# A change to a kernel

A Trainium2 kernel in Tile. Each change is traced through the code before it is run; then its result is given, and at the end why.

## The inputs

From the reference program:

~~~python
D_MODEL = 2048
BATCH = 1
SEQ = 256
DEPTH = 2
GRID_W = 64
CTX_LEN = 256
N_EVEN = (DEPTH + 1) // 2
N_ODD = DEPTH // 2
EPS = 1e-6
HY_WIDTH = D_MODEL // 2
HY_ORDER = 2
HY_SHORT = 3
HY_BANDS = 16
HY_EMB = 2 * HY_BANDS + 1
HY_FFN = 64
HY_TARGET = 1e-2
HY_FAST_PCT = 0.3
HY_SLOW_PCT = 1.5
S5_WIDTH = D_MODEL // 2
S5_GROUP = 16
S5_GROUPS = S5_WIDTH // S5_GROUP
S5_STATE = 64
S5_DT_MIN = 1e-3
S5_DT_MAX = 1e-1
EVEN_IN = (HY_ORDER + 2) * HY_WIDTH + 2 * S5_WIDTH
EVEN_MIX = HY_WIDTH + S5_WIDTH
DA_HEAD = 64
DA_HEADS = D_MODEL // (2 * DA_HEAD)
DA_QK = DA_HEADS * 2 * DA_HEAD
DA_V = DA_HEADS * 2 * DA_HEAD
ODD_IN = 2 * DA_QK + 2 * DA_V
Q_BLOCK = 128
ROPE_BASE = 10000.0
kernel_name = 'hybrid_hyena_s5_diffattn_dit'
~~~

The reference program's inputs, by name, type and shape:

~~~text
x: float32 [1, 256, 2048]
c: float32 [1, 2048]
ctx: float32 [1, 256, 2048]
c_ctx: float32 [2048]
mod_w: float32 [2, 2048, 6144]
mod_b: float32 [2, 6144]
norm_w: float32 [2, 2048]
ev_in_w: float32 [1, 2048, 6144]
ev_out_w: float32 [1, 2048, 2048]
hy_conv_w: float32 [1, 3, 3072]
hy_conv_b: float32 [1, 3072]
hy_w1: float32 [1, 33, 64]
hy_b1: float32 [1, 64]
hy_w2: float32 [1, 64, 64]
hy_b2: float32 [1, 64]
hy_w3: float32 [1, 64, 4096]
hy_b3: float32 [1, 4096]
hy_freq: float32 [1, 2, 64]
hy_skip: float32 [1, 2, 1024]
s5_a_re: float32 [1, 2, 64, 64]
s5_a_im: float32 [1, 2, 64, 64]
s5_log_dt: float32 [1, 2, 64]
s5_b_re: float32 [1, 2, 64, 64, 16]
s5_b_im: float32 [1, 2, 64, 64, 16]
s5_c_re: float32 [1, 2, 64, 16, 64]
s5_c_im: float32 [1, 2, 64, 16, 64]
s5_d: float32 [1, 1024]
s5_glu_w: float32 [1, 1024, 1024]
s5_glu_b: float32 [1, 1024]
od_in_w: float32 [1, 2048, 8192]
od_out_w: float32 [1, 2048, 2048]
da_q_norm: float32 [1, 64]
da_k_norm: float32 [1, 64]
da_lq1: float32 [1, 64]
da_lk1: float32 [1, 64]
da_lq2: float32 [1, 64]
da_lk2: float32 [1, 64]
da_subln: float32 [1, 128]
~~~

## The kernel

This version passes the check below. Parts that the changes do not touch are left out, as marked.

~~~python
import math
from contextlib import ExitStack, nullcontext
import numpy as np
import concourse.bass as bass
import concourse.tile as tile
from concourse import mybir
from concourse._compat import with_exitstack
F32 = mybir.dt.float32
F32R = mybir.dt.float32r
I32 = mybir.dt.int32
AF = mybir.ActivationFunctionType
ALU = mybir.AluOpType
MULT, ADD, SUB = ALU.mult, ALU.add, ALU.subtract
D = 2048
N = 256
EPS = 1e-6
LAM_INIT = 0.8 - 0.6 * math.exp(-0.3)
INV2PI = 0.15915494309189535
PI_A, PI_B, PI_C = 6.28125, 1.9350051879882812e-3, 3.0199159819567528e-7
LOG2E = 1.4426950408889634
LN2A, LN2B = 0.693359375, -2.12194440054690583e-4
MAGIC = 12582912.0
PI_LO = 3.1415925
def split12(x):
    x = np.asarray(x, np.float64)
    m, e = np.frexp(x)
    hi = np.ldexp(np.rint(m * 4096.0), e - 12)
    return np.stack([hi, x - hi], axis=1).astype(np.float32)
def constants():
# ... lines 30 to 61 left out
    return {
        "pick": pick,
        "ident": np.eye(128, dtype=np.float32),
        "dft": np.ascontiguousarray(dft, np.float32),
        "idft": np.ascontiguousarray(idft, np.float32),
# ... lines 67 to 70 left out
class K:
    def __init__(self, tc, pool, psum):
        self.tc, self.nc, self.pools, self.psum, self.n = tc, tc.nc, [pool], psum, 0
    def t(self, shape, tag, dt=F32, bufs=1):
        self.n += 1
        return self.pools[-1].tile(list(shape), dt, name=f"{tag}_{self.n}", tag=tag, bufs=bufs)
    def m(self, shape, tag, dt=F32, bufs=1):
        self.n += 1
        return self.pools[0].tile(list(shape), dt, name=f"{tag}_{self.n}", tag=tag, bufs=bufs)
    def e(self, shape, tag, dt=F32, bufs=1):
        self.n += 1
        return self.pools[1].tile(list(shape), dt, name=f"{tag}_{self.n}", tag=tag, bufs=bufs)
    def bank(self, tag, shape=(128, 512)):
        self.n += 1
        return self.psum.tile(list(shape), F32, name=f"ps_{tag}_{self.n}", tag=tag,
                              bufs=2)
def mm3(nc, out, lhs, rhs, start, stop):
    (lh, ll), (rh, rl) = lhs, rhs
    nc.tensor.matmul(out, lh, rh, start=start, stop=False)
    nc.tensor.matmul(out, lh, rl, start=False, stop=False)
    nc.tensor.matmul(out, ll, rh, start=False, stop=stop)
def reduce_angle(k, x, shape, tag):
    v = k.nc.vector
    n = k.t(shape, tag + "_n")
    v.tensor_scalar(n, x, INV2PI, MAGIC, op0=MULT, op1=ADD)
    v.tensor_scalar(n, n, MAGIC, None, op0=SUB)
    for c in (PI_A, PI_B, PI_C):
        v.scalar_tensor_tensor(x, n, -c, x, op0=MULT, op1=ADD)
    v.tensor_scalar(x, x, PI_LO, -PI_LO, op0=ALU.min, op1=ALU.max)
def horner(v, o, x, cs):
    v.tensor_scalar(o, x, cs[-1], 1.0, op0=MULT, op1=ADD)
    for c in cs[-2::-1]:
        v.tensor_tensor(o, o, x, op=MULT)
        v.tensor_scalar(o, o, c, 1.0, op0=MULT, op1=ADD)
# ... lines 105 to 117 left out
def rsqrt(k, x, shape, tag):
    v = k.nc.vector
    y, t = k.t(shape, tag + "y", bufs=2), k.t(shape, tag + "t", bufs=2)
    k.nc.scalar.activation(t, x, AF.Sqrt)
    v.reciprocal(y, t)
    v.tensor_tensor(t, y, y, op=MULT)
    v.tensor_tensor(t, t, x, op=MULT)
    v.tensor_scalar(t, t, -0.5, 1.5, op0=MULT, op1=ADD)
    v.tensor_tensor(y, y, t, op=MULT)
    return y
def rsqrt_bits(k, x, shape, tag):
    v = k.nc.vector
    y, t = k.t(shape, tag + "y", bufs=2), k.t(shape, tag + "t", bufs=2)
    v.tensor_scalar(y.bitcast(I32), x.bitcast(I32), -0.5, 1597463007.0, op0=MULT, op1=ADD)
    for _ in range(3):
        v.scalar_tensor_tensor(t, y, -0.5, y, op0=MULT, op1=MULT)
        v.tensor_tensor(t, t, x, op=MULT)
        v.scalar_tensor_tensor(y, t, 1.5, y, op0=ADD, op1=MULT)
    return y
def pair(k, src, shape, th, tl, bufs, pool=None):
    f = pool or k.t
    hi = f(shape, th, F32R, bufs)
    lo = f(shape, tl, F32R, bufs)
    k.nc.scalar.copy(hi, src)
    k.nc.vector.tensor_tensor(lo, src, hi.bitcast(F32), op=SUB)
    return hi, lo
def weights(k, src, shape, first=True):
    with k.tc.high_priority() if first else nullcontext():
        raw = k.m(shape, "raw", bufs=RAW)
        k.nc.sync.dma_start(raw, src)
        return pair(k, raw, shape, "whi", "wlo", SPL, k.m)
RAW, SPL = 3, 3
STEPS_E, STEPS_H, HF = 0.75, 0.5, 2
GW = 2
E0 = 5
CUTS = (17, 23, 33, 35, 39)
SU0 = 0
BLOCKS, AHEAD = (512, 512, 512, 512), 2
TB = 2
GT = 3
QT, WT = 4, 2
def s5_params(k, A, ident, P, LS, bscr, cscr):
    nc = k.nc
    v = nc.vector
    S = [128, 64]
# ... lines 163 to 175 left out
    for i in range(4):
        nc.tensor.transpose(b[:, i * 128:(i + 1) * 128], o[:, i], ident)
    PT = k.t([128, 4, 64], "s5pt")
    bv = b.rearrange("q (i a h c) -> q i a h c", i=4, a=16, h=2)
# ... lines 180 to 204 left out
    L = k.t([128, 2, 9, 64], "s5L")
# ... lines 206 to 228 left out
    def powers(o0, n, a):
        xr, xi = L[:, 0, 1:1 + n], L[:, 1, 1:1 + n]
        yr, yi = (L[:, r, a][:, None, :].to_broadcast([128, n, 64]) for r in range(2))
        zr, zi, w = L[:, 0, o0:o0 + n], L[:, 1, o0:o0 + n], u1[:, :n]
        v.tensor_tensor(zr, xr, yr, op=MULT)
        v.tensor_tensor(w, xi, yi, op=MULT)
        v.tensor_tensor(zr, zr, w, op=SUB)
        v.tensor_tensor(zi, xr, yi, op=MULT)
        v.tensor_tensor(w, xi, yr, op=MULT)
        v.tensor_tensor(zi, zi, w, op=ADD)
# ... lines 239 to 242 left out
    for n in range(9):
        for d in range(2):
            v.tensor_copy(P[:, d, :, :, :, n if d else 8 - n], Lg[:, :, n, d].rearrange("q r (t g) -> q t r g", g=4))
    v.tensor_copy(LS[:, 0], L[:, 0, 8][:, None, :].to_broadcast([128, 2, 64]))
    v.tensor_copy(LS[:, 1, 0], L[:, 1, 8])
    v.tensor_scalar(LS[:, 1, 1], L[:, 1, 8], -1.0, None, op0=MULT)
    for r, nm in enumerate(("s5_c_re", "s5_c_im")):
        CT = k.t([128, 16, 64], "s5C", bufs=2)
# ... lines 251 to 253 left out
        for q4 in range(4):
            b = k.bank("wk")
            for j in range(4):
                nc.tensor.transpose(b[:, j * 128:(j + 1) * 128], Cn[:, q4 * 4 + j].rearrange("q u p -> q (u p)"), ident)
            bv = b.rearrange("q (j h c) -> q j h c", j=4, h=2)
            for h in range(2):
                e = nc.scalar.copy if (q4 + h) % 2 else v.tensor_copy
                e(CT[64 * h:64 * h + 64, q4 * 4:q4 * 4 + 4], bv[64 * h:64 * h + 64, :, h])
        nc.sync.dma_start(cscr[:, r * 1024:r * 1024 + 1024], CT.rearrange("p a c -> p (a c)"))
    BT = []
    for r, nm in enumerate(("s5_b_re", "s5_b_im")):
        BT.append(k.t([128, 64, 16], "s5C", bufs=2))
        Bn = k.t([128, 2, 1024], "s5n")
        nc.scalar.dma_start(Bn[:, 0], A[nm][0].rearrange("d g p c -> (d g) (p c)"))
        nc.scalar.copy(Bn[:, 1], Bn[:, 0])
        for c4 in range(4):
            b = k.bank("wk")
            for j in range(4):
                nc.tensor.transpose(b[:, j * 128:(j + 1) * 128],
                                    Bn.rearrange("q u (p c) -> q (u p) c", c=16)[:, :, c4 * 4 + j], ident)
            bv = b.rearrange("q (j a h c) -> q j a h c", j=4, a=16, h=2)
            for h in range(2):
                e = nc.scalar.copy if (c4 + h) % 2 else v.tensor_copy
                e(BT[r][64 * h:64 * h + 64, :, c4 * 4:c4 * 4 + 4].rearrange("q (a c) j -> q j a c", a=16),
                  bv[64 * h:64 * h + 64, :, :, h])
    w = k.t([128, 2, 64, 16], "s5n")
    frb, fib = (f[:, :, None].to_broadcast([128, 64, 16]) for f in (fr, fi))
    v.tensor_tensor(w[:, 0], BT[1], fib, op=MULT)
    v.tensor_tensor(w[:, 1], BT[0], fib, op=MULT)
    v.tensor_tensor(BT[0], BT[0], frb, op=MULT)
    v.tensor_tensor(BT[1], BT[1], frb, op=MULT)
    v.tensor_tensor(BT[0], BT[0], w[:, 0], op=SUB)
    v.tensor_tensor(BT[1], BT[1], w[:, 1], op=ADD)
    for r in range(2):
        nc.sync.dma_start(bscr[:, r * 1024:r * 1024 + 1024], BT[r].rearrange("p a c -> p (a c)"))
def s5_load(k, scr, ct, tag="s5b"):
    x = k.t([128, 2, 2, 4, 16], tag, bufs=2)
    k.nc.sync.dma_start(x.rearrange("p r d g c -> p (r d) (g c)"),
                        scr.rearrange("p (x e y) -> p x e y", x=4, e=8)[:, :, ct])
    return x
def s5_load_twice(k, scr, ct, d):
    x = k.t([128, 2, 2, 4, 16], "s5c", bufs=2)
    b = scr[:, d * 512 + ct * 64:d * 512 + ct * 64 + 64]
    k.nc.sync.dma_start(x.rearrange("p r z g c -> p r z (g c)"),
                        bass.AP(tensor=b.tensor, offset=b.offset, ap=[list(b.ap[0]), [1024, 2], [0, 2], [1, 64]]))
    return x
def s5_load_u(k, uscr, ct):
    U = k.t([128, 8, 64], "s5U", bufs=2)
    b = uscr[ct * 128:ct * 128 + 128]
    k.nc.sync.dma_start(U, bass.AP(tensor=b.tensor, offset=b.offset, ap=[[64, 128], [16 * 512, 8], [1, 64]]))
    return U
def cprod(k, Z, X, Y, n, negate):
    v = k.nc.vector
    t = k.t(list(Z.shape), "s5t", bufs=TB)
    Yr = Y.rearrange("p r g n -> p (r g) n")
    for r, z in enumerate((Z, t)):
        if negate:
            x = X[:, r].rearrange("p z g c -> p (z g) c")[:, :, None, :].to_broadcast([128, 8, n, 16])
            v.tensor_tensor(z.rearrange("p r g n c -> p (r g) n c"), x,
                            Yr[:, :, :, None].to_broadcast([128, 8, n, 16]), op=MULT)
        else:
            x = X[:, r].rearrange("p g c -> p (g c)")[:, None, :, None].to_broadcast([128, 2, 64, n])
            v.tensor_tensor(z.rearrange("p r g c n -> p r (g c) n"), x,
                            Yr[:, :, None, :].to_broadcast([128, 8, 16, n]), op=MULT)
    v.tensor_tensor(Z[:, 0], Z[:, 0], t[:, 1], op=SUB)
    if negate:
        v.scalar_tensor_tensor(Z[:, 1], Z[:, 1], -1.0, t[:, 0], op0=MULT, op1=SUB)
    else:
        v.tensor_tensor(Z[:, 1], Z[:, 1], t[:, 0], op=ADD)
def s5_state_in(k, P, bscr, uscr, ct, hc, W, ident):
    nc = k.nc
    v = nc.vector
    g0 = ct * 4
    B, U = s5_load(k, bscr, ct), s5_load_u(k, uscr, ct)
    for d in range(2):
        H = k.t([128, 2, 4, 16, 8], "s5HG", bufs=4)
        s0 = 1 - d
        cprod(k, H, B[:, :, d], P[:, d, ct, :, :, s0:s0 + 8], 8, False)
        HT = k.t([128, 2, 4, 128], "s5T", bufs=2)
        for r in range(2):
            b = k.bank("tp")
            for j in range(4):
                nc.tensor.transpose(b[:, j * 128:(j + 1) * 128], H[:, r, j].rearrange("p a b -> p (a b)"), ident)
            (nc.vector.tensor_copy if r else nc.scalar.copy)(HT[:, r].rearrange("p a b -> p (a b)"), b)
        wb = k.bank("wk", [128, 2, 4, 64])
        for r in range(2):
            for j in range(4):
                for h in range(2):
                    nc.tensor.matmul(wb[64 * h:64 * h + 64, r, j], HT[:, r, j, 64 * h:64 * h + 64], U[:, h * 4 + j],
                                     start=True, stop=True)
        for r in range(2):
            Wv = W[:, :, d, r, hc * 4:hc * 4 + 4].rearrange("p m g -> p g m")
            if d == 0:
                nc.scalar.copy(Wv[:, :, 1:65], wb[:, r])
            else:
                v.tensor_copy(Wv[:, :, 0:64], wb[:, r])
def s5_scan(k, LS, W, half, eng):
    Lh = k.t([128, 2, 2, 2, 16], "s5Lh")
    for a in range(2):
        for d in range(2):
            eng.tensor_copy(Lh[:, a, d], LS[:, a, :, d * 32 + half * 16:d * 32 + half * 16 + 16])
    def at(sf, sb, twice=False):
        b = W[:, sf]
        dims = ([[0, 2]] if twice else []) + [[(sb - sf) * 64 + 32, 2], [1, 32]]
        return bass.AP(tensor=b.tensor, offset=b.offset, ap=[list(b.ap[0])] + dims)
    eng.memset(W[:, 0, 0], 0.0)
    eng.memset(W[:, 32, 1], 0.0)
    def step(cf, cb, nf, nb):
        t = k.t([128, 2, 2, 32], "s5st", bufs=2)
        eng.tensor_tensor(t, Lh.rearrange("p a d r g -> p a d (r g)"), at(cf, cb, True), op=MULT)
        eng.tensor_tensor(t[:, 0], t[:, 0], at(nf, nb), op=ADD)
        b = t[:, 1]
        swapped = bass.AP(tensor=b.tensor, offset=b.offset + 16, ap=[list(b.ap[0]), [32, 2], [-16, 2], [1, 16]])
        eng.tensor_tensor(at(nf, nb).rearrange("p d (r g) -> p d r g", r=2),
                          t[:, 0].rearrange("p d (r g) -> p d r g", r=2), swapped, op=ADD)
    for j in range(32):
        step(j, 32 - j, j + 1, 31 - j)
    eng.tensor_copy(W[:, 64, 1], W[:, 0, 1])
    for j in range(31):
        step(32 + j, 64 - j, 33 + j, 63 - j)
def s5_direct(k, P, bscr, cscr, uscr, td, ct):
    nc = k.nc
    v = nc.vector
    B, U = s5_load(k, bscr, ct), s5_load_u(k, uscr, ct)
    Gs = []
    kb = k.bank("wk", [128, 2, 128])
    for d in range(2):
        G = k.t([128, 2, 4, 9, 16], "s5HG", bufs=4)
        cprod(k, G, s5_load_twice(k, cscr, ct, d), P[:, d, ct], 9, True)
        Gs.append(G)
        sl = slice(1 - d, 9 - d)
        Bd = k.t([128, 2, 4, 32], "s5Bd", bufs=1)
        nc.gpsimd.memset(Bd, 0.0)
        for h in range(2):
            v.tensor_copy(Bd[64 * h:64 * h + 64, :, :, 16 * h:16 * h + 16], B[64 * h:64 * h + 64, :, d])
        for r in range(2):
            for j in range(4):
                mm = nc.tensor.matmul(kb[32 * j:32 * j + 32, d], Bd[:, r, j], G[:, r, j, sl], start=r == 0, stop=r == 1)
    ks = k.t([128, 15, 16], "s5ks", bufs=1)
    kv = kb.rearrange("q d (e c) -> q d e c", c=16)
    nc.scalar.copy(ks[:, 0:8], kv[:, 0])
    nc.scalar.copy(ks[:, 8:15], kv[:, 1, 1:8])
    v.tensor_tensor(ks[:, 7], ks[:, 7], kv[:, 1, 0], op=ADD)
    b = ks[:, 0]
    nc.sync.dma_start(td, bass.AP(tensor=b.tensor, offset=b.offset, ap=[list(b.ap[0]), [16, 8], [1, 128]]))
    T = k.t([128, 8, 128], "s5T", bufs=2)
    nc.sync.dma_start(T, bass.AP(tensor=td.tensor, offset=td.offset, ap=[[128, 128], [16 * 1024, 8], [1, 128]]))
    return (U, Gs, T), mm
def s5_out(k, U, Gs, T, hc, W, ident2, behind):
    nc = k.nc
    yb = [k.bank(t, [128, 4, 128]) for t in ("wk", "tp")]
    half = [slice(0, 64), slice(64, 128)]
    with k.tc.issue_after(behind.ins):
        for j in range(4):
            for h in range(2):
                nc.tensor.matmul(yb[h][half[h], j], U[:, h * 4 + j], T[:, j * 2 + h], start=True, stop=False)
            for d in range(2):
                for h in range(2):
                    for r in range(2):
                        nc.tensor.matmul(yb[h][half[r], j], W[half[h], d:d + 64, d, r, hc * 4 + j], Gs[d][half[h], r, j, d:d + 8],
                                         start=d == 0 and r != h, stop=d == 1)
    ys = k.t([128, 2, 8, 4, 16], "s5t", bufs=TB)
    for h in range(2):
        nc.scalar.copy(ys[:, h], yb[h].rearrange("p j (r c) -> p r j c", c=16))
    ob = k.bank("tp", [128, 8, 64])
    for r in range(8):
        for h in range(2):
            nc.tensor.matmul(ob[half[h], 7 - r], ys[:, h, r].rearrange("p a c -> p (a c)"), ident2, start=True, stop=True)
    return ob
@with_exitstack
def hybrid_kernel(ctx: ExitStack, tc: tile.TileContext, A, out):
    nc = tc.nc
    v, act, pe, dma = nc.vector, nc.scalar, nc.tensor, nc.sync
    main = ctx.enter_context(tc.tile_pool(name="main", bufs=1))
    psum = ctx.enter_context(tc.tile_pool(name="psum", bufs=1, space=bass.MemoryType.PSUM))
    dram = ctx.enter_context(tc.tile_pool(name="dram", bufs=1, space=bass.MemoryType.DRAM))
    k = K(tc, main, psum)
    def phase(name):
        class Phase:
            def __enter__(s):
                s.p = tc.tile_pool(name=name, bufs=1)
                k.pools.append(s.p.__enter__())
            def __exit__(s, *a):
                k.pools.pop()
                return s.p.__exit__(*a)
        return Phase()
    uscr = dram.tile([1024, 8, 64], F32, name="uscr")
    bscr = dram.tile([128, 2048], F32, name="bscr")
    cscr = dram.tile([128, 2048], F32, name="cscr")
    kscr = dram.tile([2, 4, 128, 1024], F32, name="kscr")
    mscr = dram.tile([8, 128, 512], F32, name="mscr")
    x1scr = dram.tile([2, 4, 128, 512], F32, name="x1scr")
    gscr = dram.tile([8, 128, 512], F32, name="gscr")
    gates = dram.tile([2, 2, 2048], F32, name="gates")
    td = [dram.tile([128, 8, 128], F32, name=f"td{i}") for i in range(8)]
    ident = k.m([128, 128], "ident")
    act.dma_start(ident, A["ident"])
    pick = k.m([128, 8], "pick")
    act.dma_start(pick, A["pick"])
    ones = k.m([128, 128], "ones")
    v.memset(ones, 1.0)
    even = phase("even")
    even.__enter__()
    P = k.e([128, 2, 8, 2, 4, 9], "s5P")
    LS = k.e([128, 2, 2, 64], "s5LS")
    def columns(name, rows):
        r = sum(n for _, n in rows)
        x = k.e([r, 128], "mrow")
        o = 0
        for src, n in rows:
            act.dma_start(x[o:o + n], src)
            o += n
        b = k.bank("tp")
        pe.transpose(b[:, :r], x, ident[:r, :r])
        c = k.m([128, r], name)
        v.tensor_copy(c, b[:, :r])
        return c
    def r128(ap):
        return ap.rearrange("(r p) -> r p", p=128)
    xa = [(A["ctx"][0], 0), (A["ctx"][0], 128), (A["x"][0], 0), (A["x"][0], 128)]
    def x_tiles():
        x = {}
        for n in range(4):
            for t, (src, r0) in enumerate(xa):
                x[t, n] = k.m([128, 512], "hlo", bufs=16)
                dma.dma_start(x[t, n], src[r0:r0 + 128, n * 512:n * 512 + 512])
        return x
    cc = columns("pk3", [(r128(A["c"][0]), 16), (r128(A["c_ctx"]), 16), (A["da_subln"], 1)])
    pk1 = columns("pk1", [(r128(A["mod_b"][0]), 48), (r128(A["mod_b"][1]), 48), (r128(A["norm_w"][0]), 16),
                          (r128(A["norm_w"][1]), 16)])
    def conditioning():
        t = k.e([128, 16, 32], "cst")
        v.memset(t, 0.0)
        for s in range(2):
            act.activation(t[:, :, s], cc[:, 16 * s:16 * s + 16], AF.Silu)
        return t
    cst = conditioning()
    def quarters(b, kk, w, first=0, last=15):
        for q in range(4):
            pe.matmul(b[32 * q:32 * q + 32, :128], cst[:, kk], w[:, q * 128:q * 128 + 128], start=kk == first, stop=kk == last)
    def modulation(layer, r, m):
        if r == 2:
            gate_rows(layer, m)
            return
        mods[layer, r] = (mod_scale if r else mod_columns)(layer, r, m)
    mods = {}
    def mod_columns(layer, r, m):
        b = k.bank("tp", [128, 4, 128])
        for j in range(4):
            pe.transpose(b[:, j], m[:, j * 128:j * 128 + 128], ident)
        o = k.m([128, 4, 4, 2], f"mod{layer}{r}", bufs=1)
        bias = pk1[:, layer * 48 + r * 16:layer * 48 + r * 16 + 16].rearrange("p (j q) -> p j q", j=4)
        v.tensor_tensor(o, b.rearrange("p j (q s) -> p j q s", q=4)[:, :, :, :2],
                        bias[:, :, :, None].to_broadcast([128, 4, 4, 2]), op=ADD)
        return o.rearrange("p j q s -> p (j q) s")
    def gate_rows(layer, m):
        b = k.bank("tp")
        pe.matmul(b[:8], pick, m, start=True, stop=True)
        g = k.e([8, 512], "mrow" if layer == 0 else "qt", bufs=1 if layer == 0 else QT)
        bias = A["mod_b"][layer, 4096:6144].rearrange("(j q c) -> q j c", j=4, q=4)
        for s in range(2):
            dma.dma_start(g[4 * s:4 * s + 4].rearrange("q (j c) -> q j c", j=4), bias)
        v.tensor_tensor(g, g, b[:8], op=ADD)
        for s in range(2):
            dma.dma_start(gates[layer, s].rearrange("(j q c) -> q j c", j=4, q=4), g[4 * s:4 * s + 4].rearrange("q (j c) -> q j c", j=4))
    def gate(layer, s, n, tag, bufs):
        g = k.t([128, 512], tag, bufs=bufs)
        r = gates[layer, s, n * 512:n * 512 + 512]
        dma.dma_start(g, bass.AP(tensor=r.tensor, offset=r.offset, ap=[[0, 128], [1, 512]]))
        return g
    def mod_scale(layer, r, m):
        sc = mod_columns(layer, r, m)
        nw = pk1[:, 96 + layer * 16:112 + layer * 16][:, :, None].to_broadcast([128, 16, 2])
        v.scalar_tensor_tensor(sc, sc, 1.0, nw, op0=ADD, op1=MULT)
        return sc
    def normalise(ssq, n):
        rs = k.m([128, n], f"rs{n}", bufs=2)
        v.tensor_reduce(rs, ssq, axis=mybir.AxisListType.X, op=ADD)
        v.tensor_scalar(rs, rs, 1.0 / D, EPS, op0=MULT, op1=ADD)
        return rsqrt(k, rs, [128, n], f"rsq{n}")
    def hidden_tile(xn, d, sc, sh, bufs):
        b = k.bank("tp")
        for t in range(4):
            pe.transpose(b[:, t * 128:t * 128 + 128], xn[t, d // 4][:, d % 4 * 128:d % 4 * 128 + 128], ident)
        hf = k.t([128, 512], "hf", bufs=bufs)
        hi = k.m([128, 512], "hhi", F32R, 16)
        lo = k.m([128, 512], "hlo", F32R, 16)
        v.tensor_scalar(hf[:, :256], b[:, :256], sc[:, 1:2], sh[:, 1:2], op0=MULT, op1=ADD)
        act.activation(hf[:, 256:], b[:, 256:], AF.Identity, scale=sc[:, 0:1], bias=sh[:, 0:1])
        act.copy(hi, hf)
        v.tensor_tensor(lo, hf, hi.bitcast(F32), op=SUB)
        return hi, lo
    def halves(src, f, tag):
        x = f([128, 2, 256], tag, F32R, 16)
        act.copy(x[:, 0], src)
        v.tensor_tensor(x[:, 1], src, x[:, 0].bitcast(F32), op=SUB)
        return x[:, 0], x[:, 1]
    def mixed(src):
        hi, lo = pair(k, src, [128, 512], "hhi", "hlo", 16, k.m)
        return [(hi[:, s * 256:s * 256 + 256], lo[:, s * 256:s * 256 + 256]) for s in range(2)]
    def hidden_half(xn, d, sc, sh, s):
        b = k.bank("tp")
        for t in range(2):
            pe.transpose(b[:, t * 128:t * 128 + 128], xn[2 * s + t, d // 4][:, d % 4 * 128:d % 4 * 128 + 128], ident)
        hf = k.t([128, 256], "hf", bufs=2)
        act.activation(hf, b[:, :256], AF.Identity, scale=sc[:, 1 - s:2 - s], bias=sh[:, 1 - s:2 - s])
        return halves(hf, k.e, "h1") if s else halves(hf, k.m, "hhi")
    def cols128(W, col, nk):
        def piece(o):
            return weights(k, W[o * 1024:o * 1024 + 1024, col:col + 128].rearrange("(a p) m -> p a m", p=128), [128, 8, 128])
        for o in range(nk // 8):
            hi, lo = piece(o)
            for a in range(8):
                yield o * 8 + a, hi[:, a], lo[:, a]
    def project(W, col, h, lo_tok=0, n_tok=512, steps=0):
        b = k.bank("acc")
        nk = len(h)
        for kk, hi, lo in cols128(W, col, nk):
            s = slice(lo_tok, lo_tok + n_tok)
            mm3(nc, b[:, :n_tok], (hi, lo), (h[kk][0][:, s], h[kk][1][:, s]), kk == 0, kk == nk - 1)
            if kk % (nk // 2) == 0:
                fill(steps)
        return b
    def rows(W, col, h, toks, bs, k0, k1):
        for o in range(k0, k1, 2):
            hi, lo = weights(k, W[o * 128:o * 128 + 256, col:col + 512].rearrange("(a p) m -> p a m", p=128), [128, 2, 512])
            for b, t in zip(bs, toks):
                for a in range(2):
                    s = slice(t % 2 * 128, t % 2 * 128 + 128)
                    hh, hl = h[o + a][t // 2]
                    mm3(nc, b, (hh[:, s], hl[:, s]), (hi[:, a], lo[:, a]), o + a == 0, o + a == len(h) - 1)
    def project_rows(W, col, h, toks, done):
        bs = [k.bank("acc" if i < 2 else "aux") for i in range(len(toks))]
        rows(W, col, h, toks, bs, 0, len(h))
        for b, t in zip(bs, toks):
            done(t, b)
    def run(g):
        for _ in g:
            pass
    def late():
        steps = [(layer, r, j, i) for layer, r in ((0, 2), (1, 0), (1, 1)) for j in range(4) for i in range(4)]
        def load(layer, r, j, i):
            ws = []
            for z in (2 * i, 2 * i + 1):
                w = k.e([128, 2, 512], "gw", bufs=GW)
                c0 = r * 2048 + j * 512
                dma.dma_start(w, A["mod_w"][layer][z * 256:z * 256 + 256, c0:c0 + 512].rearrange("(a p) m -> p a m", p=128))
                ws += [(2 * z + a, w[:, a]) for a in range(2)]
            return ws
# ... lines 603 to 620 left out
    def fill(n):
        due[0] += n
        while due[0] >= 1:
            due[0] -= 1
            next(rest, None)
# ... lines 626 to 630 left out
    spill = {u: dram.tile([128, 512], F32, name=f"spill_{u[0]}{u[1]}") for u in units}
    def conv(m, b, pt):
        b = b.rearrange("p (s t) -> p s t", s=2)
        w0, w1, w2 = (pk2[:, a * 24 + m:a * 24 + m + 1] for a in range(3))
        act.activation(pt, b, AF.Identity, scale=w1, bias=pk2[:, 72 + m:73 + m])
        v.scalar_tensor_tensor(pt[:, :, 1:], b[:, :, :255], w0, pt[:, :, 1:], op0=MULT, op1=ADD)
        v.scalar_tensor_tensor(pt[:, :, :255], b[:, :, 1:], w2, pt[:, :, :255], op0=MULT, op1=ADD)
    def unit(kind, i, steps):
        b = project(W_in, {"sg": 5120, "hg": 3072, "hp": 0}[kind] + i * 128, h, steps=steps)
        with tc.high_priority():
            o = k.e([128, 512], "out", bufs=2)
            if kind == "hp":
                conv(i, b, o.rearrange("p (s t) -> p s t", s=2))
            else:
                act.activation(o, b, AF.Silu)
            dma.dma_start(spill[kind, i], o)
    with phase("start"):
# ... lines 648 to 651 left out
        w1 = k.t([33, 64], "hyw1")
        w2 = k.t([64, 64], "hyw2")
        act.dma_start(ft, A["featT"])
        act.dma_start(w1, A["hy_w1"][0])
        act.dma_start(w2, A["hy_w2"][0])
        h2 = k.t([65, 256], "h2T")
        v.memset(h2[64:65], 1.0)
        prev = ft
        for i, w in enumerate((w1, w2)):
            b = k.bank("wk")
            pe.matmul(b[:64, :256], w, prev, start=True, stop=True)
            z = k.t([64, 256], "hyz")
            v.tensor_scalar(z, b[:64, :256], sm[:, 2 * i:2 * i + 1], sm[:, 2 * i + 1:2 * i + 2], op0=ADD, op1=MULT)
            reduce_angle(k, z, [64, 256], "hyr")
            dst = z if i == 0 else h2[:64]
            act.activation(dst, z, AF.Sin)
            prev = dst
        h2h, h2l = pair(k, h2, [65, 256], "h2h", "h2l", 1)
        dft = k.t([128, 6, 2, 128], "dft", F32R)
        nc.gpsimd.dma_start(dft, A["dft"])
        blocks, todo, tiles = [], [], {}
        for w in BLOCKS:
            c0 = sum(BLOCKS[:len(blocks)])
            blocks.append((c0, w))
            for r in (1, 0):
                kk = 0
                while kk < 16:
                    n = (2 if kk * w // 512 % 4 == 0 else 1) * 512 // w
                    todo.append((c0, r, kk, n, w))
                    kk += n
        todo.reverse()
        def ensure(mb):
            while todo and sum(w for _, w in tiles.values()) * 4 * 128 < mb * 1048576:
                c0, r, kk, n, w = todo.pop()
                two = n * w == 1024
                t = k.e([128, n, w], "gw", bufs=GW) if two else k.m([128, n, w], "hhi", bufs=16)
                src = A["mod_w"][0][kk * 128:kk * 128 + n * 128, r * 2048 + c0:r * 2048 + c0 + w]
                dma.dma_start(t, src.rearrange("(a p) m -> p a m", p=128))
                for i in range(n):
                    tiles[c0, r, kk + i] = t[:, i], w
        ensure(E0)
        x = x_tiles()
        ssq = k.t([128, 4, 4], "ssq")
        for (t, n), xt in x.items():
            scr = k.t([128, 512], "s5nat")
            act.activation(scr, xt, AF.Square, accum_out=ssq[:, t, n:n + 1])
        rs = normalise(ssq, 4)
        for (t, n), xt in x.items():
            v.tensor_scalar(xt, xt, rs[:, t:t + 1], None, op0=MULT)
        def filters(q):
            dq = k.t([128, 2, 256], "decay")
            act.dma_start(dq, A["decay"][:, :, q * 256:q * 256 + 256].rearrange("e p c -> p e c"))
            for i in range(2):
                w3 = k.t([65, 2, 256], "hyw3", bufs=2)
                c0 = i * 2048 + q * 256
                w3a = A["hy_w3"][0].rearrange("f (i d c) -> f i d c", i=2, d=2)[:, i, :, q * 256:q * 256 + 256]
                act.dma_start(w3[:64], w3a)
                act.dma_start(w3[64:65], A["hy_b3"].rearrange("o (i d c) -> o i d c", i=2, d=2)[:, i, :, q * 256:q * 256 + 256])
                w3h, w3l = pair(k, w3, [65, 2, 256], "hyw3h", "hyw3l", 1)
                hf = k.t([128, 2, 2, 256], "s5C", bufs=2)
                for e in range(2):
                    b = k.bank("wk", [128, 2, 256])
                    es = slice(e * 128, e * 128 + 128)
                    mm3(nc, b, (h2h[:, es], h2l[:, es]), (w3h, w3l), True, True)
                    v.tensor_tensor(hf[:, e], b, dq[:, e][:, None, :].to_broadcast([128, 2, 256]), op=MULT)
                v.memset(hf[0:1, 0, 1], 0.0)
                s, d = (k.t([128, 2, 256], n, bufs=1) for n in ("hys", "hyd"))
                v.tensor_tensor(s, hf[:, :, 0], hf[:, :, 1], op=ADD)
                v.tensor_tensor(d, hf[:, :, 0], hf[:, :, 1], op=SUB)
                act.activation(hf, hf, AF.Abs)
                v.tensor_tensor(hf[:, 0], hf[:, 0], hf[:, 1], op=ADD)
                v.tensor_tensor(hf[:, 0, 0], hf[:, 0, 0], hf[:, 0, 1], op=ADD)
                l1 = k.bank("wk")[:, :256]
                pe.matmul(l1, ones, hf[:, 0, 0], start=True, stop=True)
                il, sk = k.t([128, 256], "hyil"), k.t([128, 256], "hysk")
                v.reciprocal(il, l1)
                sr = A["hy_skip"][0, i, q * 256:q * 256 + 256]
                act.dma_start(sk, bass.AP(tensor=sr.tensor, offset=sr.offset, ap=[[0, 128], [1, 256]]))
                Kt = k.t([128, 4, 256], "s5L", bufs=1)
                for part, src in enumerate((s, d)):
                    sh, sl = pair(k, src, [128, 2, 256], "hysh", "hysl", 2)
                    b = k.bank("wk", [128, 2, 256])
                    for z in range(2):
                        for e in range(2):
                            f = part * 2 + e if z == 0 or e == part else 4 + part
                            mm3(nc, b[:, z], (dft[:, f, 0], dft[:, f, 1]), (sh[:, e], sl[:, e]), e == 0, e == 1)
                    Kp = Kt[:, 2 * part:2 * part + 2]
                    v.tensor_tensor(Kp, b, il[:, None, :].to_broadcast([128, 2, 256]), op=MULT)
                    if part == 0:
                        v.tensor_tensor(Kp, Kp, sk[:, None, :].to_broadcast([128, 2, 256]), op=ADD)
                dma.dma_start(kscr[i, q], Kt.rearrange("p f c -> p (f c)"))
        for q in range(2):
            filters(q)
        su = [k.t([128, 512], "su", bufs=8) for _ in range(8)]
        h = []
        def vectors(c0, w, r):
            b = k.bank("aux")
            for kk in range(16):
                while (c0, r, kk) not in tiles:
                    ensure(sum(w for _, w in tiles.values()) / 2048 + .01)
                quarters(b, kk, tiles[c0, r, kk][0])
                if kk % 4 == 3:
                    next(su_steps, None)
            m = k.e([128, 128], "mrow", bufs=1)
            act.copy(m, b[:, :128])
            b = k.bank("tp")[:, :128]
            pe.transpose(b, m, ident)
            o = k.t([128, 4, 2], f"mc{r}", bufs=2)
            bias = pk1[:, r * 16 + c0 // 128:r * 16 + c0 // 128 + 4]
            v.tensor_tensor(o, b.rearrange("p (q s) -> p q s", q=4)[:, :, :2], bias[:, :, None].to_broadcast([128, 4, 2]), op=ADD)
            return o
        def hidden_block(c0, w):
            d0, nd = c0 // 128, w // 128
            sc, sh = (vectors(c0, w, r) for r in (1, 0))
            nw = pk1[:, 96 + d0:96 + d0 + nd][:, :, None].to_broadcast([128, nd, 2])
            v.scalar_tensor_tensor(sc, sc, 1.0, nw, op0=ADD, op1=MULT)
            ensure((c0 + w) / 64 + AHEAD)
            for d in range(nd):
                h.append(hidden_tile(x, d0 + d, sc[:, d], sh[:, d], HF))
        def s5_inputs(c0, w, first, last):
            nd, nu = w // 128, 1024 // w
            for c in range(0, 8, nu):
                src = W_in[c0:c0 + w, 4096 + c * 128:4096 + (c + nu) * 128]
                hi, lo = weights(k, src.rearrange("(a p) m -> p a m", p=128), [128, nd, nu * 128], c0 > SU0)
                for z in range(nu):
                    ct = c + z
                    b = k.bank("acc")
                    for a in range(nd):
                        ms = slice(z * 128, z * 128 + 128)
                        mm3(nc, b, (hi[:, a, ms], lo[:, a, ms]), h[c0 // 128 + a], a == 0, a == nd - 1)
                    if first:
                        act.copy(su[ct], b)
                    elif not last:
                        v.tensor_tensor(su[ct], su[ct], b, op=ADD)
                    else:
                        u = k.t([128, 8, 64], "hf", bufs=HF)
                        v.tensor_tensor(u, su[ct].rearrange("p (c s) -> p s c", s=8), b.rearrange("p (c s) -> p s c", s=8), op=ADD)
                        dma.dma_start(uscr[ct * 128:ct * 128 + 128], u)
                    yield
        su_steps = iter(())
        for j, bl in enumerate(blocks):
            hidden_block(*bl)
            run(su_steps)
            if j < 2:
                filters(2 + j)
            su_steps = s5_inputs(*bl, j == 0, j == len(blocks) - 1)
        run(su_steps)
        s5_params(k, A, ident, P, LS, bscr, cscr)
        pk2 = columns("pk2", [(A["hy_conv_w"][0].rearrange("j (r p) -> (j r) p", p=128), 72),
                              (r128(A["hy_conv_b"][0]), 24),
                              (r128(A["s5_d"][0]), 8), (r128(A["s5_glu_b"][0]), 8)])
    with phase("s5"):
        ident2 = k.t([128, 64], "ident2")
        v.tensor_tensor(ident2, ident[:, :64], ident[:, 64:], op=ADD)
        def s5_first(half):
            W = k.t([128, 65, 2, 2, 16], "s5W", bufs=2)
            for hc in range(4):
                s5_state_in(k, P, bscr, uscr, half * 4 + hc, hc, W, ident)
            return W
        def direct(ct):
            return s5_direct(k, P, bscr, cscr, uscr, td[ct], ct)
        def s5_second(half, W, now):
            s5_scan(k, LS, W, half, v)
            for hc in range(4):
                ct = half * 4 + hc
                then = direct(ct + 1) if ct < 7 else now
                ob = s5_out(k, *now[0], hc, W, ident2, then[1])
                now = then
                y = k.t([128, 8, 64], "s5y", bufs=1)
                dma.dma_start(y, uscr[ct * 128:ct * 128 + 128])
                v.scalar_tensor_tensor(y, y, pk2[:, 96 + ct:97 + ct], ob, op0=MULT, op1=ADD)
                g = k.t([128, 512], "s5ys", bufs=1)
                act.activation(g.rearrange("p (c s) -> p s c", s=8), y, AF.Gelu_apprx_tanh)
                dma.dma_start(gscr[ct], g)
            return now
        Ws = [s5_first(half) for half in range(2)]
        now = direct(0)
        for half in range(2):
            now = s5_second(half, Ws[half], now)
        for u in units[:CUTS[0]]:
            unit(*u, STEPS_E)
    with phase("hyena"):
        dft = k.t([128, 4, 2, 128], "dft", F32R)
        nc.gpsimd.dma_start(dft, A["dft"][:, :4])
        inv = k.t([128, 4, 2, 128], "idft", F32R)
        nc.gpsimd.dma_start(inv, A["idft"])
        for q in range(4):
            parts = {}
            for j in range(3):
                for c in range(2):
                    pt = k.t([128, 2, 256], "part", bufs=6)
                    dma.dma_start(pt.rearrange("p s t -> p (s t)"), spill["hp", j * 8 + q * 2 + c])
                    parts[j, c] = pt
            def by_time(j):
                for e in range(2):
                    b = k.bank("tp", [128, 2, 2, 128])
                    for s in range(2):
                        for c in range(2):
                            pe.transpose(b[:, s, c], parts[j, c][:, s, e::2], ident)
                    yield b.rearrange("p s c m -> p (s c m)")
            def split(x):
                return pair(k, x, [128, 512], "uh", "ul", 2)
            ut = [split(b) for b in by_time(0)]
            for i in range(2):
                Kt = k.t([128, 4, 256], "hyK", bufs=2)
                dma.dma_start(Kt.rearrange("p f c -> p (f c)"), kscr[i, q])
                U = k.t([128, 4, 2, 256], "hyU")
                for part in range(2):
                    bs = []
                    for e in range(2):
                        b = k.bank("wk")
                        mm3(nc, b, (dft[:, part * 2 + e, 0], dft[:, part * 2 + e, 1]), ut[e], True, True)
                        bs.append(b.rearrange("p (s c) -> p s c", s=2))
                    ev = k.t([128, 2, 256], "hyt", bufs=3)
                    act.copy(ev, bs[0])
                    v.tensor_tensor(U[:, 2 * part], ev, bs[1], op=ADD)
                    if part == 0:
                        v.tensor_tensor(U[:, 1], ev, bs[1], op=SUB)
                    else:
                        v.tensor_tensor(U[:, 3], bs[1], ev, op=SUB)
                ys, ob = [], []
                Kr, Ki = (Kt[:, z:z + 2][:, :, None, :].to_broadcast([128, 2, 2, 256]) for z in (0, 2))
                for r, (Ka, Kb) in enumerate(((Kr, Ki), (Ki, Kr))):
                    y, t = k.t([128, 2, 2, 256], "hyy", bufs=2), k.t([128, 2, 2, 256], "hyz", bufs=2)
                    v.tensor_tensor(y, U[:, :2], Ka, op=MULT)
                    v.tensor_tensor(t, U[:, 2:], Kb, op=MULT)
                    v.tensor_tensor(y, y, t, op=ADD if r else SUB)
                    ys.append(y)
                for e in range(2):
                    t = k.t([128, 2, 2, 256], "hyz", bufs=2)
                    for r in range(2):
                        v.tensor_tensor(t[:, r], ys[r][:, 0], ys[r][:, 1], op=SUB if (r + e) % 2 else ADD)
                    fh, fl = pair(k, t.rearrange("p r s c -> p r (s c)"), [128, 2, 512], "yh", "yl", 2)
                    f = [(fh[:, r], fl[:, r]) for r in range(2)]
                    ob.append(k.bank("wk"))
                    for r in range(2):
                        mm3(nc, ob[e], (inv[:, 2 * r + e, 0], inv[:, 2 * r + e, 1]), f[r], r == 0, r == 1)
                if i == 0:
                    ut = []
                    for e, b in enumerate(by_time(1)):
                        x = k.t([128, 512], "hyt", bufs=3)
                        act.copy(x, b)
                        v.tensor_tensor(x, ob[e], x, op=MULT)
                        ut.append(split(x))
            ob = [[k.t([128, 512], "hyt", bufs=3), x] for x in ob]
            for x, b in ob:
                act.copy(x, b)
            u = []
            for c in range(2):
                b = k.bank("tp", [128, 2, 2, 128])
                for s in range(2):
                    for e in range(2):
                        pe.transpose(b[:, s, e], ob[e][0][:, s * 256 + c * 128:s * 256 + c * 128 + 128], ident)
                y = parts[2, c]
                yv = y.rearrange("p s (m e) -> p s m e", e=2)
                v.tensor_tensor(yv, b.rearrange("p s e m -> p s m e"), yv, op=MULT)
                u.append(y)
            for c in range(2):
                ct = q * 2 + c
                g = k.t([128, 512], "hyt", bufs=3)
                dma.dma_start(g, spill["hg", ct])
                v.tensor_tensor(g, u[c].rearrange("p s t -> p (s t)"), g, op=MULT)
                dma.dma_start(mscr[ct], g)
            for u in units[CUTS[q]:CUTS[q + 1]]:
                unit(*u, STEPS_H)
    with phase("glu"):
        gp, gs = [], []
        for ct in range(8):
            g = k.t([128, 512], "g", bufs=8)
            dma.dma_start(g, gscr[ct])
            gs.append(g)
            gp.append(pair(k, g, [128, 512], "gh", "gl", 8))
        for u in units[CUTS[4]:]:
            unit(*u, STEPS_H)
        run(rest)
        mx = []
        for ct in range(8):
            g = k.t([128, 512], "mixed", bufs=2)
            dma.dma_start(g, mscr[ct])
            mx.append(mixed(g))
        for ct in range(8):
            sg = k.t([128, 512], "sg", bufs=2)
            dma.dma_start(sg, spill["sg", ct])
            b = project(A["s5_glu_w"][0], ct * 128, gp)
            si = k.t([128, 512], "si", bufs=2)
            act.activation(si, b, AF.Sigmoid, bias=pk2[:, 104 + ct:105 + ct])
            v.tensor_tensor(sg, sg, si, op=MULT)
            v.tensor_tensor(sg, sg, gs[ct], op=MULT)
            mx.append(mixed(sg))
    even.__exit__(None, None, None)
    odd = phase("odd")
    odd.__enter__()
    lq = k.e([128, 4, 64], "qt", bufs=QT)
    for i, nm in enumerate(("da_lq1", "da_lq2", "da_lk1", "da_lk2")):
        act.dma_start(lq[:, i], bass.AP(tensor=A[nm].tensor, offset=A[nm].offset, ap=[[0, 128], [1, 64]]))
    v.tensor_tensor(lq[:, 0:2], lq[:, 0:2], lq[:, 2:4], op=MULT)
    ls, le, nlam = k.e([128, 2], "ls"), k.e([128, 2], "le"), k.e([128, 1], "nlam")
# ... lines 949 to 955 left out
    for i, nm in enumerate(("da_q_norm", "da_k_norm")):
        act.dma_start(nw[:, i], bass.AP(tensor=A[nm].tensor, offset=A[nm].offset, ap=[[0, 128], [1, 64]]))
    v.tensor_scalar(nw[:, 0], nw[:, 0], 0.125, None, op0=MULT)
    rope = k.e([128, 2, 2, 64], "qt", bufs=QT)
# ... lines 960 to 969 left out
    def last_gates():
        m = k.t([128, 512], "gsum")
        for j in range(4):
            b = k.bank("aux")
            for kk in range(16):
                w = k.e([128, 512], "qt", bufs=QT)
                dma.dma_start(w, A["mod_w"][1][kk * 128:kk * 128 + 128, 4096 + j * 512:4608 + j * 512])
                quarters(b, kk, w)
                if kk % 4 == 3 and kk < 15:
                    yield
            act.copy(m[:, j * 128:j * 128 + 128], b[:, :128])
# ... lines 981 to 984 left out
    def heads(i, tl, b, dst, t0):
# ... lines 986 to 1009 left out
        for c in range(4):
            pe.transpose(tb[:, c], yf[:, c * 128:c * 128 + 128], ident)
        dst(tb, t0)
    def keys(K):
        def put(tb, t0):
            for m in range(2):
                s, o = slice(64 * m, 64 * m + 64), slice(64 - 64 * m, 128 - 64 * m)
                hi = K[m][s, :, t0:t0 + 128]
                act.copy(hi, tb[s])
                v.tensor_tensor(K[m][o, :, t0:t0 + 128], tb[s], hi.bitcast(F32), op=SUB)
        return put
    def queries(Q):
        def put(tb, t0):
            for m in range(2):
                s, o = slice(64 * m, 64 * m + 64), slice(64 - 64 * m, 128 - 64 * m)
                hi, lo = (Q[m][z][:, :, t0:t0 + 128] for z in range(2))
                for p in (s, o):
                    act.copy(hi[p], tb[s])
                for p in (s, o):
                    v.tensor_tensor(lo[p], tb[s], hi[s].bitcast(F32), op=SUB)
        return put
# ... lines 1031 to 1063 left out
    with phase("attention"):
        hl = [x[1] for x in h]
        om = []
        for c in range(4):
# ... lines 1068 to 1073 left out
            for hd in range(4):
# ... lines 1075 to 1078 left out
                for qt in range(2):
# ... lines 1080 to 1082 left out
                    for m in range(2):
                        b = k.bank("wk")
                        for part in range(2):
                            pe.matmul(b, qT[m][part][:, hd, qt * 128:qt * 128 + 128], kT[m][:, hd], start=part == 0, stop=part == 1)
                        v.tensor_reduce(mx[:, m:m + 1], b, axis=mybir.AxisListType.X, op=ALU.max, negate=True)
                        p = k.t([128, 512], "prob", bufs=4)
                        act.activation(p, b, AF.Exp, bias=mx[:, m:m + 1], accum_out=z[:, m:m + 1])
# ... lines 1090 to 1095 left out
                    for t in range(4):
                        pe.transpose(tb[:, t], ps[0][:, t * 128:t * 128 + 128], ident)
                    act.copy(wT[qt], tb)
                ob = k.bank("tp")
                for qt in range(2):
# ... lines 1101 to 1109 left out
                    v.tensor_scalar(o2, b[:, :128], r, None, op0=MULT)
                    pe.transpose(ob[:, qs], o2, ident)
                o = k.t([128, 256], "og", bufs=2)
                v.scalar_tensor_tensor(o, ob[:, :256], sw, gt, op0=MULT, op1=MULT)
                om.append([None, halves(o, k.m, "hlo")])
                next(rest)
        def residual(n, t, b):
            g, xt = gate(1, 0, n, "prob", 4), k.t([128, 512], "prob", bufs=4)
            dma.dma_start(xt, x1scr[t - 2, n])
            v.tensor_tensor(g, b, g, op=MULT)
            v.tensor_tensor(g, g, xt, op=ADD)
            dma.dma_start(out[0, t * 128 - 256:t * 128 - 128, n * 512:n * 512 + 512], g)
# ... lines 1122 to 1132 left out
_INS = ["x", "c", "ctx", "c_ctx", "mod_w", "mod_b", "norm_w", "ev_in_w", "ev_out_w", "hy_conv_w", "hy_conv_b",
# ... lines 1134 to 1136 left out
def build(nc, inputs):
    arrays, aps = {}, {}
    for name, a in list(inputs.items()) + list(constants().items()):
        a = np.ascontiguousarray(a)
        arrays[f"in_{name}_dram"] = a
        aps[name] = nc.dram_tensor(f"in_{name}_dram", a.shape, mybir.dt.from_np(a.dtype), kind="ExternalInput").ap()
    out = nc.dram_tensor("out_0_dram", (1, N, D), F32, kind="ExternalOutput").ap()
    with tile.TileContext(nc) as tc:
        hybrid_kernel(tc, aps, out)
    return arrays
def kernel(**inputs):
    import concourse.bacc as bacc
    from concourse.bass_utils import run_bass_kernel_spmd
    nc = bacc.Bacc("TRN2", target_bir_lowering=False, num_devices=1)
    arrays = build(nc, {n: inputs[n] for n in _INS})
    r = run_bass_kernel_spmd(nc, [arrays], core_ids=[0])
    return r.results[0]["out_0_dram"]
~~~

## The check

Each version is built for the chip and then run in the instruction-level simulator with its race detector on. The run must end, and the outputs must be finite and agree with the reference within bounds. A version can fail by a data race, a semaphore race, a deadlock, NaN or inf, wrong values, a read of memory that it has not written, or a refusal by the build. The simulator fills memory that was never written with NaN and refuses most reads of bytes that still belong to an earlier tile. Tile gives a tile its slot at its first write; tiles of one tag take their slots in the order in which the code first writes them, while other ready work may be reordered; a deadlock over slots is found when the kernel is built.

## Change 1, to the kernel above

~~~diff
--- before.py
+++ after.py
@@ -406,12 +406,13 @@
     with k.tc.issue_after(behind.ins):
         for j in range(4):
             for h in range(2):
-                nc.tensor.matmul(yb[h][half[h], j], U[:, h * 4 + j], T[:, j * 2 + h], start=True, stop=False)
+                for z in range(2):
+                    nc.tensor.matmul(yb[h][half[z ^ h], j], U[half[z], h * 4 + j], T[half[z], j * 2 + h], start=True, stop=False)
             for d in range(2):
                 for h in range(2):
                     for r in range(2):
                         nc.tensor.matmul(yb[h][half[r], j], W[half[h], d:d + 64, d, r, hc * 4 + j], Gs[d][half[h], r, j, d:d + 8],
-                                         start=d == 0 and r != h, stop=d == 1)
+                                         start=False, stop=d == 1)
     ys = k.t([128, 2, 8, 4, 16], "s5t", bufs=TB)
     for h in range(2):
         nc.scalar.copy(ys[:, h], yb[h].rearrange("p j (r c) -> p r j c", c=16))
@@ -794,9 +795,10 @@
             run(su_steps)
             if j < 2:
                 filters(2 + j)
+            elif j == 2:
+                s5_params(k, A, ident, P, LS, bscr, cscr)
             su_steps = s5_inputs(*bl, j == 0, j == len(blocks) - 1)
         run(su_steps)
-        s5_params(k, A, ident, P, LS, bscr, cscr)
         pk2 = columns("pk2", [(A["hy_conv_w"][0].rearrange("j (r p) -> (j r) p", p=128), 72),
                               (r128(A["hy_conv_b"][0]), 24),
                               (r128(A["s5_d"][0]), 8), (r128(A["s5_glu_b"][0]), 8)])
~~~

### Trace

1. The diff, hunk by hunk.
- Hunk 1a, `s5_out`: the single matmul `U[:, h*4+j]` × `T[:, j*2+h]` (K=128, M=64, N=128) into `yb[h][half[h], j]` becomes two K=64 matmuls, one per `z`. Each reads `U[half[z]]`, `T[half[z]]` and writes `yb[h][half[z ^ h], j]`, `start=True`. PSUM banks: `yb[0]` tag "wk", `yb[1]` tag "tp".
- Hunk 1b: the W×G matmuls change from `start=d == 0 and r != h` to `start=False`.
- Hunk 2: `s5_params` moves from after the block loop to trip j == 2. It touches tags "s5C", "s5L", "s5n", "s5pt", banks "wk", tiles P and LS, and DRAM `bscr`, `cscr`.

2. Are the values kept? `yb[h]` is [128, 4, 128] fp32: 4×128×4 = 2048 bytes, one whole bank. Before: `yb[h][half h, j]` = full U·T plus WG for r = h; `yb[h][other half, j]` = WG for r ≠ h, opened at d = 0. Later `ob` is formed from `ys[:, h, r]` against `ident2` = `ident[:, :64] + ident[:, 64:]`, which adds partition p and p+64. After: for h=0, z=0 writes partitions 0–63 and z=1 writes 64–127; for h=1, z=0 writes 64–127 and z=1 writes 0–63. Each half holds the partial contraction over 64 rows of U and T, and the `ident2` matmul sums the two. The arithmetic is unchanged.

3. Do the written-bits hold with `start=False`? The Trainium skill, "PSUM — Partial Sum Buffer", states that a starting matmul clears the bits of the whole bank on the quadrants it writes, leaves data alone, and sets bits on its own columns. Trip j=0, bank `yb[0]`: z=0 clears quadrants 0–1 and sets columns 0–127; z=1 does the same on quadrants 2–3. All four WG matmuls into this bank (d, r) then find set bits and add. Trip j=1 clears the bits of columns 0–127, whose sums were finished at d=1 of j=0, and opens 128–255. Trip j=3 opens 384–511 likewise. Every region read by `nc.scalar.copy(ys[:, h], ...)` is started and complete.

4. Are the new operands legal? `U[half[z], h*4+j]` is [64, 64], `T[half[z], j*2+h]` is [64, 128]; both start at partition 0 or both at 64. Outputs start at 0 or 64. The tile positions (row, column) are (0,0), (64,64), (0,64), (64,0), all on 32-partition boundaries. U and T are fully written by their DMAs in `s5_direct` before `s5_out`.

5. Neighbours on TensorE, before the change. Order for one j, as row tile → bank: full array → yb0, full array → yb1, then per d: row 0 → yb0 (r=0,1), row 64 → yb1 (r=0,1). `W[half[h]]` ties the row tile to h, so among the 64-row matmuls bank `yb[0]` was written only by row tile 0 and `yb[1]` only by row tile 64. That is the purpose of two banks indexed by h.

6. Neighbours after the change, j=0:
- a: row 0 → yb0, partitions 0–63
- b: row 64 → yb0, partitions 64–127
- c: row 0 → yb1, partitions 64–127
- e: row 64 → yb1, partitions 0–63
- f: row 0 → yb0, partitions 0–63 (d=0, h=0, r=0)
- g: row 0 → yb0, partitions 64–127 (r=1), adding onto b's columns 0–127
- then row 64 → yb1, partitions 0–63 (follows e, same row tile), and row 64 → yb1, partitions 64–127, adding onto c.

Do different row tiles now share a bank? a and b do, back to back, on different quadrants; so do c and e. Worse, b (row 64) and g (row 0) write the same bank, the same quadrants 2–3 and the same columns; c (row 0) and the last matmul (row 64) do so in yb1. The PSUM page states that different row tiles may not access one bank at the same time, that software must synchronise them, and that such writes into one bank × quadrant raise a collision.

7. Does anything order them? The Trainium skill, "TensorE: Matmul & The Clock Gate", states that matmuls start and end in program order, but that those on different row tiles run concurrently, starting nanoseconds apart. All of a to g are 64×64 tiles, with no full-array matmul between b and g. Tile gives two TensorE instructions queue order only, which does not suffice across row tiles. `issue_after(behind.ins)` adds NoSync edges to one earlier matmul, not waits inside the group. No semaphore separates b from g. The pattern recurs for every j and all 8 values of ct.

8. Hunk 2. At j == 2 all four `filters` calls (q = 0, 1, then j = 0, 1) are already traced, so "s5C" (bufs 2) and "s5L" tiles of `filters` precede those of `s5_params` in write order, as before. `BT[0]` and `BT[1]` fill both "s5C" slots after the CT stores. The pool and tags are the same, so space does not grow. The call now precedes `s5_inputs` for blocks 2 and 3 and `hidden_block` 3; these use "acc", "aux", "tp", "hf", "su" and touch neither P, LS, `bscr` nor `cscr`, first read in phase "s5". Parts of `s5_params` are left out; the printed lines read no `h` or `su`. No fault appears here.

9. Weighing. Values, written-bits, operand positions and the moved call close. The open fault is in steps 6 and 7: TensorE writes from row tiles 0 and 64 into one PSUM bank, same quadrants, with no wait, first at ct = 0, j = 0 in `yb[0]`. It is present on every schedule, as the matmuls accumulate in code order. The forecast is a PSUM bank conflict reported as a data race; a refusal at build is the lesser possibility.

Verdict before the run: it fails with a data race (chance of passing: 14 in 100).

### Result

The version failed with a data race.

~~~text
PsumBankConflict: PSUM bank conflict (core 0): PE WRITE(ps_wk_764_3751) and the earlier PE WRITE(ps_wk_764_3751) both use PSUM bank 3, partitions 64-95, and nothing orders them: the earlier instruction is PE instruction #2528 and engine PE is only synchronized with PE instructions through #2477. PSUM collision: two Tensor Engine matmuls from different row tiles (stationary operands at SBUF partitions 0 and 64, tiling mode 64x64) write the same PSUM bank quadrant (partitions 64-127 and 64-127) without ordering. The PE array runs different row tiles of one tiling mode concurrently; on trn2 this is NRT error 1004 (PSUM_COLLISION) at 4 or more fp32 columns per matmul and silently wrong sums at 1-2 columns.
Prior Instruction I-3762 :  PE Matmult out=[dt.float32@ps_wk_764_3751_set+32768:[[512, 64], [1, 128]]] in=[dt.float32@s5HG_681_3412_set+592:[[1152, 64], [1, 128]], dt.float32@s5W_560_2745_set+112:[[4160, 64], [64, 64]]] start_tensor_calc=False stop_tensor_calc=True tile_size=(64, 64) tile_position=(0, 64) 
Current Instruction I-3766 :  PE Matmult out=[dt.float32@ps_wk_764_3751_set+32896:[[512, 64], [1, 128]]] in=[dt.float32@s5T_686_3437_set+65792:[[1024, 64], [1, 128]], dt.float32@s5U_675_3389_set+32832:[[512, 64], [1, 64]]] start_tensor_calc=True stop_tensor_calc=False tile_size=(64, 64) tile_position=(64, 64) 
~~~

## Trying a fix

Steps 6 and 7 found it. The message pairs their kinds of writes across trips: I-3762, row tile 0, `d=1, h=0, r=1` at `j=0`; I-3766, row tile 64, `z=1, h=0` at `j=1` (offset 128). `half[z ^ h]` set it off; each bank needs one row tile.

~~~diff
--- before.py
+++ after.py
@@ -408,13 +408,14 @@
             for h in range(2):
                 for z in range(2):
-                    nc.tensor.matmul(yb[h][half[z ^ h], j], U[half[z], h * 4 + j], T[half[z], j * 2 + h], start=True, stop=False)
+                    nc.tensor.matmul(yb[z][half[h], j], U[half[z], h * 4 + j], T[half[z], j * 2 + h], start=True, stop=z != h)
             for d in range(2):
                 for h in range(2):
                     for r in range(2):
-                        nc.tensor.matmul(yb[h][half[r], j], W[half[h], d:d + 64, d, r, hc * 4 + j], Gs[d][half[h], r, j, d:d + 8],
-                                         start=False, stop=d == 1)
+                        nc.tensor.matmul(yb[h][half[h], j], W[half[h], d:d + 64, d, r, hc * 4 + j], Gs[d][half[h], r, j, d:d + 8],
+                                         start=False, stop=d == 1 and r == 1)
     ys = k.t([128, 2, 8, 4, 16], "s5t", bufs=TB)
     for h in range(2):
-        nc.scalar.copy(ys[:, h], yb[h].rearrange("p j (r c) -> p r j c", c=16))
+        for z in range(2):
+            nc.scalar.copy(ys[half[z], h], yb[z][half[h]].rearrange("p j (r c) -> p r j c", c=16))
     ob = k.bank("tp", [128, 8, 64])
     for r in range(8):
~~~

Row tile 0 now writes only `yb[0]`, row tile 64 only `yb[1]`. Output `h` lies in `half[h]` of both banks; four copies place its two parts in the two halves of `ys[:, h]`, which `ident2` adds as before. Each region is started once before its W×G sums. Copies that shift partitions by 64 already occur in `queries`. No tile is added; the main risk is a later fault hidden behind the first, perhaps from the moved `s5_params`. Chance of passing: 88 in 100.

The patched version passed the check.

The run confirms that no conflict is left in the simulator; the patched version was not run on a chip. The patch cures the fault and keeps both hunks. It gives up the separate column tiles of `r=0` and `r=1`, and takes four copies for two.

"`half[z ^ h]` set it off": the loop over `z` into `yb[h]` did, whichever half is chosen. "Each region is started once before its W×G sums": regions with `z != h` get none. "each bank needs one row tile" is stricter than the message's rule, which forbids only unordered writes to one bank quadrant.

## Why change 1 failed

By the message and the Trainium skill, "PSUM — Partial Sum Buffer", row tiles of one tiling mode run concurrently and must not write one bank × quadrant unsynchronised, whatever the columns. In the passing kernel `h` picked both the row tile (`half[h]`) and the bank (`yb[h]`) for the 64×64 matmuls. A chip is at risk: at 128 fp32 columns both sources give error 1004 if the writes overlap in time.

The trace in hindsight. Steps 6 and 7 decided it: the split on z puts both row tiles into each bank.

Step 9, "first at ct = 0, j = 0": the reported pair spans j=0 and j=1, row tile 0 first, on disjoint columns; the trace did not list it. Step 5, "full array → yb0": that matmul is 128×64. Step 2's "The arithmetic is unchanged" is true of the terms summed, but the fp32 sums are grouped differently.

Step 7's "No semaphore separates b from g" was a guess about the schedule; that earlier pair went unreported, and the message does not say why. Step 9's "present on every schedule" has no more support: the message shows one schedule, and the reported pair does not accumulate onto shared columns. Step 8 rested partly on left-out lines; the patched version keeps the moved `s5_params` and passes, which settles it for the simulator.

To carry over. When a 128-row matmul is split into 64-row matmuls, list row tile, bank and quadrant for every TensorE write, across the loop boundary as well as within one trip. Unordered writes from two row tiles of one tiling mode to the same bank × quadrant can collide even on disjoint columns.
